# A change to a kernel

A Trainium2 kernel in raw Bass. Each change is traced through the code before it is run; then its result is given, and at the end why.

## The inputs

From the reference program:

~~~python
D_MODEL = 1024
BATCH = 1
SEQ = 512
DEPTH = 1
DEC_BATCH = 8
DEC_SEQ = 8
PAST_LEN = 4096
PAGE_SIZE = 128
EPS = 1e-6
D_FF = ((8 * D_MODEL // 3 + 127) // 128) * 128
GLA_WIDTH = D_MODEL // 2
GLA_HEADS = 4
GLA_DV = GLA_WIDTH // GLA_HEADS
GLA_DK = GLA_DV // 2
GLA_QK_WIDTH = GLA_HEADS * GLA_DK
GLA_GATE_RANK = 16
GLA_TAU = 16.0
GLA_CHUNK = 16
S5_WIDTH = D_MODEL - GLA_WIDTH
S5_P = 16
S5_GROUPS = S5_WIDTH // S5_P
S5_N = 64
S5_DT_MIN = 0.001
S5_DT_MAX = 0.1
MIX_WIDTH = GLA_WIDTH + S5_WIDTH
CROSS_HEADS = 4
CROSS_DH = D_MODEL // CROSS_HEADS
MEM_LEN = 256
IN_SIZES = (GLA_QK_WIDTH, GLA_QK_WIDTH, GLA_WIDTH, GLA_GATE_RANK, GLA_WIDTH, S5_WIDTH)
IN_WIDTH = sum(IN_SIZES)
SPLIT_POINTS = tuple(int(s) for s in np.cumsum(IN_SIZES)[:-1])
kernel_name = "hymba_gla_s5_macaron_decode_step"
~~~

The reference program's inputs, by name, type and shape:

~~~text
x_prompt: float32 [1, 512, 1024]
x_sample: float32 [8, 8, 1024]
state_gla: float32 [1, 8, 4, 64, 128]
state_s5_re: float32 [1, 8, 32, 64]
state_s5_im: float32 [1, 8, 32, 64]
cache_mem_k: float32 [1, 8, 256, 4, 256]
cache_mem_v: float32 [1, 8, 256, 4, 256]
mem_prompt: float32 [1, 256, 1024]
g_ffn1: float32 [1, 1024]
w_ffn1_gu: float32 [1, 1024, 5632]
w_ffn1_down: float32 [1, 2816, 1024]
g_mix: float32 [1, 1024]
w_in: float32 [1, 1024, 2064]
w_gla_gate: float32 [1, 16, 256]
b_gla_gate: float32 [1, 256]
g_gla_out: float32 [1, 128]
s5_lambda_re: float32 [1, 32, 64]
s5_lambda_im: float32 [1, 32, 64]
s5_log_dt: float32 [1, 32]
s5_b_re: float32 [1, 32, 64, 16]
s5_b_im: float32 [1, 32, 64, 16]
s5_c_re: float32 [1, 32, 16, 64]
s5_c_im: float32 [1, 32, 16, 64]
s5_d: float32 [1, 32, 16]
s5_w_glu: float32 [1, 32, 16, 16]
s5_b_glu: float32 [1, 32, 16]
w_out: float32 [1, 1024, 1024]
g_cross: float32 [1, 1024]
g_mem: float32 [1, 1024]
w_cq: float32 [1, 1024, 1024]
w_ckv: float32 [1, 1024, 2048]
w_co: float32 [1, 1024, 1024]
g_ffn2: float32 [1, 1024]
w_ffn2_gu: float32 [1, 1024, 5632]
w_ffn2_down: float32 [1, 2816, 1024]
g_final: float32 [1024]
~~~

## The kernel

This version passes the check below. Parts that the changes do not touch are left out, as marked.

~~~python
import math
from contextlib import ExitStack
import concourse.bass as bass
from concourse import mybir
F32 = mybir.dt.float32
F32R = mybir.dt.float32r
I32 = mybir.dt.int32
ALU = mybir.AluOpType
ACT = mybir.ActivationFunctionType
AX = mybir.AxisListType.X
P = 128
D = 1024
KD = D // P
TP, NB, BT = 512, 8, 8
TS = NB * BT
T = TP + TS
TH = T // 2
NT = (T + P - 1) // P
# ... lines 19 to 22 left out
H, DK, DV, RANK = 4, 64, 128, 16
# ... lines 24 to 38 left out
MW = 10752
C_ID, C_SCAN, C_MASK, C_CHUNK, C_BATCH = 0, P, P + T, P + T + 7 * CH, P + T + 7 * CH + C5P
C_END = C_BATCH + NB
G_FFN1, G_MIX, G_CROSS, G_FFN2, G_FINAL, G_MEM = range(6)
def hymba_kernel(nc, A, O, consts):
    with ExitStack() as ctx:
        def sb(name, shape, dt=F32):
            return ctx.enter_context(nc.sbuf_tensor(name, shape, dt))
        def alias(name, floats, dt=F32):
            with nc.sbuf_tensor(name, [P, floats], dt) as t:
                return t
        sems = {}
        def S(name):
            if name not in sems:
                sems[name] = ctx.enter_context(nc.semaphore(name))
            return sems[name]
        cst = sb("cst", [P, C_END])
        ident = cst[:, C_ID:C_ID + P]
# ... lines 57 to 77 stand in the diff
        gs, us, act = (gua[:, i, :] for i in range(3))
        mst = sb("mst", [P, 24])
        ARr = alias("ARr", 16 * T + MW, F32R)
        AR = sb("AR", [P, 16 * T + MW])
        PR = AR[:, 0:16 * T].rearrange("p (f t) -> p f t", t=T)
        MM = AR[:, 16 * T:16 * T + MW]
        def view(base, at, *dims):
            n = 1
            for d in dims:
                n *= d
            v = base[:, at:at + n]
            if len(dims) == 1:
                return v
            names = "abcd"[:len(dims)]
            return v.rearrange(f"p ({' '.join(names)}) -> p {' '.join(names)}",
                               **{k: d for k, d in zip(names[1:], dims[1:])})
        PS = ctx.enter_context(nc.psum_tensor("PS", [P, 8, 512], F32))
# ... lines 95 to 105 left out
        QP = view(Hs, 0, 2, T)
        KS = PR[:, 6:8, :]
        TOT = {1: zb, 2: gs.rearrange("p (f n) -> p f n", f=2), 4: view(MM, 10384, 2, T // 4), 8: view(MM, 8896, 2, T // 8),
               16: view(MM, 10672, 2, TP // 16), 32: view(MM, 9040, 2, TP // 32), 64: view(MM, 10736, 2, NCH)}
        vtok = view(MM, 4608, NT, H * DV)
        zg = gs[:]
        zt = sq[:]
        wgate = view(MM, 8896, H * DK)
        GATE_ROWS = (0, 32, 64, 112)
        bgate = view(MM, 9152, 2)
        ggla = view(MM, 9154, 1)
        wzg = view(MM, 9168, KD, RANK)
        Sall = view(Xs, 0, 2, NCH + 1, DV)
        S0 = view(Xs, 2304, 2, NB, DV)
        o_tok = view(Xs, 4352, 18, DV)
        ktok = view(Xs, 6912, NT, 2 * P)
        kem = view(Xs, 8192, NB, 2, DK)
# ... lines 123 to 129 stand in the diff
        tc = view(MM, 4608, G, C5P)
        sg = view(MM, 6656, G, C5P)
        sm = view(cst, C_SCAN, 15, G)
        x0 = view(MM, 9776, NB, G)
        s1 = view(MM, 10032, NB, G)
        bglu = view(MM, 10288, 4)
        Win = view(Hs, 0, G, P)
        TT = view(Hs, 4096, G, P)
        bU, bV, BV, Bb = (view(AR, 512 * i, G, P5) for i in range(4))
        cU, cV = (view(AR, 2048 + 512 * i, G, P5) for i in range(2))
        pr, pi = (view(AR, 3072 + 288 * i, G, L5 + 1) for i in range(2))
        prr, pir = (view(AR, 3648 + 256 * i, G, L5) for i in range(2))
        x0s = view(AR, 4160, NB, G)
        dd = AR[0:P5, 4416:4416 + G]
        prep = AR[:, 4448:5120]
        WT = view(AR, 5120, G, L5, P5)
        Kt = AR[0:P5, 5120:9216].rearrange("p (g j) -> p g j", g=G)
        ktmp = AR[0:P5, 0:G * P5].rearrange("p (g q) -> p g q", g=G)
        nat = view(MM, 5120, 4, P)
        nat2 = view(MM, 5632, 4, P)
        gnat = nat2[0:6 * KD, 2, :]
        x0n = view(MM, 6144, 2, P)
        x0sn = view(MM, 6400, 2, P)
        u2 = view(AR, 0, G, C5)
        UT = AR[0:C5, 8 * T:8 * T + 4096].rearrange("p (g s q) -> p g s q", g=G, s=L5)
        zin = view(Hs, 0, G, C5P)
        zz = view(Hs, 2048, G, C5P)
        dw_buf = [view(Hs, 8192 + 512 * i, 448) for i in range(2)]
        Y2 = Hs[0:C5, 0:4096].rearrange("p (t j) -> p t j", t=L5)
# ... lines 159 to 165 stand in the diff
        KVT = view(MM, 0, 16, M)
        KVN = view(MM, 4096, 2, 2 * D)
        VT = view(MM, 2048, 2, D)
        V_BANK = ((0, 2), (1, 2))
        mh = view(ARr, 8 * T, KD, M)
        ml = view(ARr, 0, KD, M)
        mnat = view(MM, 2048, 2, D)
        msq = view(MM, 0, D)
        mdiag = view(MM, 1024, 2, P)
        qT = PR[:, 0:8, :]
        PT = view(AR, 8 * T, H, 2, TP)
        KB = [view(Hs, 2048 * i, 2, D) for i in range(4)]
        KB += [view(Xs, 4096, 2, D), view(Xs, 6144, 2, D), KB[0], KB[1]]
        VB = [KB[2], KB[3], KB[4], KB[5], view(MM, 0, 2, D), view(MM, 2048, 2, D), view(AR, 2048, 2, D), KB[4]]
        KBT = [[view(Hs, 8192, 2, M), view(Hs, 8704, 2, M), view(AR, 8704, 2, M), view(MM, 10240, 2, M)],
               [view(Xs, 2048 + 512 * i, 2, M) for i in range(4)]]
        pp = view(Xs, 0, H, M)
        att = view(Xs, 1024, 16)
        os = view(Xs, 1040, 2, M)
        attd = view(Xs, 1552, 16)
        ppd = view(Xs, 8192, 2, M)
        qz = view(MM, 8192, KD, NB, 4 * BT)
        PTz = view(AR, 0, 2, H, NB, 4 * BT)
        ROWS = dict(prompt=(1, 2, 4, 5), decode=(3, 6))
        EXPS = dict(prompt=(4, 8, 13, 17), decode=(9, 18))
# ... lines 191 to 198 stand in the diff
        e1, e2, e4, e5 = (sq[:, i // 2, i % 2 * TH:i % 2 * TH + TH] for i in range(4))
        A11, A12, S1, S2, S4, A22, S3 = range(7)
        def operand(v, j, low):
            if j >= A22:
                return (xl if low else xh)[:, 0:HK, TH + P * (j - A22):TH + P * (j - A22 + 1)]
            return view(ARr, 16 * T + 1024 * (5 * (v % 2) + j) + 512 * low, HK, P)
        def operands(v, j, n, low):
            return view(ARr, 16 * T + 1024 * (5 * (v % 2) + j), n, 1024)[:, :, 512 * low:512 * low + 512]
        yy = PR[:, 0:8, :]
        YB = (4, 6, 0, 2, 4)
        LEAVE = (1, 3, 2, 4, 0)
        yo = view(MM, 0, NT, D)
        yst = view(MM, NT * D, 3, NT)
        xsq = gua.rearrange("p i t -> p (i t)")[:, 0:D]
        xdiag = sq[:, 0, :]
        xin = view(MM, 0, NT, D)
        row_means, roots, row_tmp = mst[:, 6:6 + NT], mst[:, 12:12 + NT], mst[:, 18:18 + NT]
# ... lines 216 to 223 left out
        def ffn(which):
            f0 = 0
            for i, nf in enumerate(FGROUPS):
# ... lines 227 to 241 left out
        sevens = {n for n, (g, i) in enumerate(blocks) if i >= g.get("seven", g["n"])}
# ... lines 243 to 275 left out
        g_scaled, g_act, hid, hid_hi, hid_lo = (S(n) for n in (
            "g_scaled", "g_act", "hid", "hid_hi", "hid_lo"))
        gla_out, s5_out, kv_out = S("gla_out"), S("s5_out"), S("kv_out")
        y_out = S("y_out")
        POINT = {name: i + 1 for names in (
            ("c_mm", "x0_mm", "kt_mm", "zg_mm", "z_mm", "s1_mm", "kvs_mm"),
            ("bb_ok", "tables_ok", "q_ok", "keep_ok", "ptz_zero"),
            ("ktd_ok", "wzg_ok", "zg_ok", "scan_ok", "s1_ok", "sp_ok", "s1o_ok", "qp_ok", "qm_ok", "oms_ok"))
            for i, name in enumerate(names)}
        def level_count(r):
            return 3 * r if r <= 4 else 12 + 2 * (r - 4)
        block = ctx.enter_context(nc.Block())
        class Mark:
            def __init__(self, eng):
                self.eng, self.n = eng, {}
            def __call__(self, ins, name, by=1):
                ins.then_inc(S(name), by)
# ... lines 293 to 299 stand in the diff
                e.dma_start(xin[:, 0:4, k * P:(k + 2) * P],
                            A["x_prompt"][0, :, k * P:(k + 2) * P].rearrange("(n p) d -> p n d", p=P)).then_inc(kb_in[k // 2], 16)
            def parameters(i):
                with nc.allow_non_contiguous_dma(reason="16-column rows of w_in, small parameters"):
                    if i == 1:
                        for a in range(2):
                            e.dma_start(nat2[0:G, 0, a * 64:(a + 1) * 64], A["s5_lambda_re"][0]).then_inc(S("d_s5"), 16)
                            e.dma_start(nat2[0:G, 1, a * 64:(a + 1) * 64], A["s5_lambda_im"][0]).then_inc(S("d_s5"), 16)
                        e.dma_start(sm[:, 0, :], A["s5_log_dt"].broadcast_to([P, G])).then_inc(S("d_s5"), 16)
                    if 2 <= i <= 3:
                        a = i - 2
                        part = A[("s5_b_re", "s5_b_im")[a]][0].rearrange("g n p -> n g p")
                        e.dma_start(bU[64 * a:64 * a + 64], part).then_inc(S("d_s5"), 16)
                        e.dma_start(bV[64 * (1 - a):64 * (1 - a) + 64], part).then_inc(S("d_s5"), 16)
                        e.dma_start(nat[:, :, 64 * a:64 * a + 64],
                                    A[("s5_c_re", "s5_c_im")[a]][0].rearrange("(j g) p n -> (g p) j n", j=4)).then_inc(S("d_s5"), 16)
                    if i == 4:
                        e.dma_start(dd, A["s5_d"][0].rearrange("g p -> p g")).then_inc(S("d_s5"), 16)
                        for a, nm in enumerate(("state_s5_re", "state_s5_im")):
# ... lines 319 to 364 left out
            for n in range(4, groups[W_O]["n0"] + 4):
# ... lines 366 to 384 left out
                if n == groups[KV]["n0"] + 5:
# ... lines 386 to 389 left out
                    for a, nm in enumerate(("re", "im")):
# ... lines 391 to 415 left out
            for m, j in enumerate(LEAVE):
# ... lines 417 to 422 left out
            e.wait_ge(y_out, 16 * NT)
        @block.gpsimd
        def _(e):
            e.memset(mean_d[:], 1.0 / D).then_inc(s_const, 1)
            e.memset(eps[:], EPS).then_inc(s_const, 1)
            e.memset(one[:], 1.0).then_inc(s_const, 1)
            e.memset(acc[:, T:], 0.0).then_inc(s_const, 1)
            e.memset(mst[:], 1.0).then_inc(s_const, 1)
            def sums(m):
# ... lines 432 to 434 left out
                e.memset(acc[:, 0:T], 0.0).then_inc(acc_zero, 1)
                e.wait_ge(acc_zero, m)
                for k in range(KD - 1 if m == 4 else KD):
# ... lines 438 to 440 left out
                    e.tensor_tensor(acc[:, 0:T], acc[:, 0:T], sq[:, k % 2, :], ALU.add).then_inc(acc_ready, 1)
# ... lines 442 to 536 left out
            def s5_tables():
# ... lines 538 to 558 left out
                for w in (1, 2, 4, 8, 16, 32):
                    ng = min(G, 512 // w)
                    for gg in (slice(g, g + ng) for g in range(0, G, ng)):
                        times(tc[:, gg, w:2 * w], sg[:, gg, w:2 * w], tc[:, gg, 0:w], sg[:, gg, 0:w], wide(cs, w)[:, gg], wide(sn, w)[:, gg],
                              view(AR, 0, ng, w), view(AR, 512, ng, w))
# ... lines 564 to 566 left out
            def plain_lows(i):
                for v in range(FIRST_UNIT[i], FIRST_UNIT[i + 1]):
# ... lines 569 to 573 left out
                    TTT(operand(v, A22, 1), raw[:, (n + 1) % 4, 512:1024].rearrange("p (k n) -> p k n", k=HK),
# ... lines 575 to 613 left out
            sums(3)
            for i in range(2, 5):
                plain_lows(i)
            sums(4)
        @block.tensor
        def _(e):
            mark = Mark(e)
            def mm(out, lhsT, rhs, start=True, stop=True, **kw):
                return e.matmul(out, lhsT, rhs, start=start, stop=stop, **kw)
            def dense(n, par, K, xa, xb, width=TH, parts=2, ready=None, inside=None, each=None, ahead=False):
                e.wait_ge(w_lo, seq(n) + 3)
                if not ahead:
                    e.wait_ge(ps_free, seq(n) + 1)
                b0 = 6 if ahead else 2 * par
                last = None
                for i in range(K):
# ... lines 630 to 636 stand in the diff
                                      start=(i == 0 and wi == 0), stop=(i == K - 1 and wi == 2))
                    if inside and i == inside[1]:
                        inside[0]()
                    if each:
                        each(i)
                last.then_inc(mm_done, 1)
            def dense_group(gi, xa, xb, ready=None, in_first=None, **kw):
                g = groups[gi]
                first = 0
                if ready or in_first:
                    first = 2
                    dense(g["n0"], 0, g["K"], xa, xb, ready=ready, inside=in_first and (in_first, KD - 3), **kw)
                    dense(g["n0"] + 1, 1, g["K"], xa, xb, **kw)
                for i in range(first, g["n"]):
                    dense(g["n0"] + i, i % 2, g["K"], xa, xb, **kw)
            def mean_squares(src, mean, b):
                mm(bank(b, 512), mean[:], src[:, 0:512])
                return mm(bank(b + 1, T - 512), mean[:], src[:, 512:T])
            def rms(m):
# ... lines 656 to 659 left out
                mean_squares(acc, mean_d, 4).then_inc(ss, 1)
            def spread_roots():
                for j in range(NT):
# ... lines 663 to 671 left out
            def turn_x(k):
# ... lines 673 to 677 left out
                for j in range(NT):
# ... lines 679 to 702 left out
                    last = e.transpose(bank(6, P, at=256 + j * P), x0sn[:, j, :], ident)
                last.then_inc(S("pe_points"), 1)
            def s5_matrices():
                e.wait_ge(S("s5_mat"), 24)
                for r in range(8):
                    if r >= 2:
                        e.wait_ge(S(("win_a", "s5_v")[r % 2]), r // 2)
                    for j in range(4):
                        last = e.transpose(bank(4 + r % 2, P, at=j * P), WT[:, 4 * r + j, :, :].rearrange("p s q -> p (s q)"), ident)
                    last.then_inc(S("win_mm"), 1)
                    if r == 1:
                        for i in range(8):
                            for q in range(4):
                                g = 8 * q + i
                                last = mm(PS[32 * q:32 * q + P5, 6 + i // 4, (i % 4) * P:(i % 4 + 1) * P], Bb[:, g, :],
                                          CA[:, g, 0:L5, :].rearrange("p j q -> p (j q)"), skip_group_check=True)
# ... lines 719 to 725 stand in the diff
            def unit(v):
                n, first, U = units[v], v in FIRST_UNIT, u_bank(v)
                lo, hi, lo_t, hi_t = slice(0, HK), slice(HK, KD), slice(0, TH), slice(TH, T)
                base = HK if v >= FIRST_FFN2 else 0
                e.wait_ge(S("lo_a"), 2 * v + 1)
                if v == 0:
                    e.wait_ge(S("prep_in"), 4)
                if first:
                    e.wait_ge(ps_free, seq(n) + 1)
                if v >= 2:
                    e.wait_ge(S("c_ok"), 2 * v - 2)
                product(v, A11, U, xh[:, lo, lo_t], xl[:, lo, lo_t])
                if first:
                    if v:
                        e.wait_ge(S("c_ok"), 2 * v - 1)
                    product(v, A12, 1, xh[:, hi, lo_t], xl[:, hi, lo_t])
# ... lines 742 to 746 left out
                e.wait_ge(S("t1_lo"), base + HK)
                product(v, S1, 2, tok_h[:, :, 0, :], tok_l[:, :, 0, :])
                if not first:
                    product(v, A12, 1, xh[:, hi, lo_t], xl[:, hi, lo_t])
                e.wait_ge(S("t_lo"), base + HK)
                e.wait_ge(S("e_ok"), 4 * v + 1)
                product(v, S2, U, tok_h[:, :, 2, :], tok_l[:, :, 2, :], begins=False)
                e.wait_ge(S("e_ok"), 4 * v + 2)
                product(v, S4, 2, xh[:, hi, hi_t], xl[:, hi, hi_t], begins=False)
                e.wait_ge(S("lo_a"), 2 * v + 2)
                product(v, A22, 3, tok_h[:, :, 3, :], tok_l[:, :, 3, :])
                e.wait_ge(S("e_ok"), 4 * v + 3)
                e.wait_ge(S("lo_s"), 2 * v + 2)
                product(v, S3, U, tok_h[:, :, 1, :], tok_l[:, :, 1, :], begins=False)
            def seven_group(i, within=None, each=None):
# ... lines 762 to 764 left out
                for b in range(KD):
# ... lines 766 to 769 left out
                    dense(groups[gi]["n0"] + b, b % 2, groups[gi]["K"], yh, yl, ready=(hid_lo, groups[gi - 1]["f0"]) if b == 0 else None,
# ... lines 771 to 773 left out
            dense(0, 0, KD, xh, xl, ready=(x_lo, 0), each=turn_next)
            e.wait_ge(x_ev[0], 4)
            e.wait_ge(x_ev[1], 4)
            dense(1, 1, KD, xh, xl)
            dense(2, 0, KD, xh, xl, inside=(spread_roots, 0), ahead=True)
            dense(3, 1, KD, xh, xl)
            parameters_turn()
            for n in range(4, 8):
                dense(n, n % 2, KD, xh, xl)
# ... lines 783 to 785 left out
            dense_group(4, xh, xl)
            dense_group(5, yh, yl, ready=(hid_lo, groups[4]["f0"]))
            s5_matrices()
            def gate_rank(k0):
# ... lines 790 to 792 left out
                for j in range(2):
                    for c in range(4):
                        k = k0 + c
                        pair = wzg[:, k - c // 3:k + 2 - c // 3, :].rearrange("p k r -> p (k r)")
                        last = mm(PS[32 * c:32 * c + 32, 6 + j, 0:TH], pair, h[:, k, j * TH:(j + 1) * TH],
# ... lines 798 to 828 left out
            def gate_products(i):
# ... lines 830 to 832 left out
                for j in range(2):
                    last = mm(bank(4 + 2 * i + j, TH), wgate[:, i * P:(i + 1) * P], zg[:, j * TH:(j + 1) * TH])
# ... lines 835 to 878 left out
            def glu(f):
                if f == 0:
# ... lines 881 to 883 left out
                    e.wait_ge(S("vtok_ok"), NT)
                if f >= 2:
                    e.wait_ge(S("sig_ok"), f - 1)
                for j in range(2):
                    last = mm(bank(4 + 2 * (f % 2) + j, TH), wglu[:, f, :], zT[:, f, j * TH:(j + 1) * TH])
# ... lines 889 to 924 left out
            for b in range(16):
                dense(n0 + b, b % 2, KD, xh, xl, ready=(x_lo, 8) if b == 0 else None,
# ... lines 927 to 957 left out
            def turn_k():
                e.wait_ge(S("lev_g"), 12)
                e.wait_ge(S("lev_ok"), level_count(5) + 2)
                for j in range(NT):
# ... lines 962 to 973 left out
            def chunk_states(f):
                e.wait_ge(S("ktok_ok"), NT)
                if f == 0:
                    e.wait_ge(S("lev_ok"), level_count(4))
                for c in range(NCH):
                    for hd, a in heads(f):
                        o0 = (c % 2) * CH
                        last = mm(PS[a:a + DK, state_bank(f, c), (c // 2) * DV:(c // 2 + 1) * DV],
                                  ktok[o0:o0 + CH, c // 2, hd * DK:(hd + 1) * DK],
                                  vtok[o0:o0 + CH, c // 2, hd * DV:(hd + 1) * DV])
                last.then_inc(S("kv_mm"), 1)
            def inside_chunks(hh):
# ... lines 986 to 988 left out
                for j in range(4):
                    for f in range(2):
                        for o0 in (0, CH):
                            at = (j % 2) * 2 * DV + f * DV
                            last = mm(PS[o0:o0 + CH, 4 + 2 * hh + j // 2, at:at + DV], SCp[o0:o0 + CH, 2 * f + hh, j, :],
                                      vtok[o0:o0 + CH, j, (2 * f + hh) * DV:(2 * f + hh + 1) * DV], start=at == 0,
                                      stop=(j == 0 and o0 == 0), skip_group_check=True)
                last.then_inc(S("oin_mm"), 1)
            def decode_outputs():
                e.wait_ge(S("st_ok"), NCH)
                for f in range(2):
                    for hd, a in heads(f):
                        mm(PS[a:a + TS, 3, f * DV:(f + 1) * DV], SCs[a:a + TS, f, :], vtok[a:a + TS, 4, f * DV:(f + 1) * DV],
# ... lines 1002 to 1004 left out
                for b in range(NB):
                    for f in range(2):
                        for hd, a in heads(f):
                            last = mm(PS[a:a + TS, 3, f * DV:(f + 1) * DV], QM[a:a + DK, f, b, :], S0[a:a + DK, f, b, :],
                                      start=False, stop=b == NB - 1, skip_group_check=True)
                last.then_inc(S("o_mm"), 1)
            def across_chunks():
                e.wait_ge(S("st_ok"), 2 * NCH)
                e.wait_ge(S("oin_mm"), 2)
                for jj in range(2):
                    for c in range(max(1, 4 * jj), 4 * jj + 4):
                        o0, j = (c % 2) * CH, c // 2
                        for f in range(2):
                            for hd, a in heads(f):
                                at = (j % 2) * 2 * DV + f * DV
                                last = mm(PS[o0:o0 + CH, 4 + 2 * (hd % 2) + jj, at:at + DV], QP[a:a + DK, f, c * CH:(c + 1) * CH],
# ... lines 1021 to 1035 left out
            def sample_products():
                e.wait_ge(S("kem_ok"), 1)
                for f in range(2):
                    for b in range(NB):
                        for hd, a in heads(f):
                            last = mm(PS[a:a + DK, 4 + 2 * f + b // 4, (b % 4) * DV:(b % 4 + 1) * DV],
                                      kem[a:a + TS, b, f, :], vtok[a:a + TS, 4, f * DV:(f + 1) * DV])
# ... lines 1043 to 1058 left out
            def memory_values(n, i):
                c, p = divmod(i - KD, 4)
                e.wait_ge(w_lo, seq(n) + 3)
                for j in range(2):
# ... lines 1063 to 1066 left out
                    for kk in range(2):
                        for wi, (w, x) in enumerate(((wh, mh), (wh, ml), (wl, mh))):
                            last = mm(bank(V_BANK[c][j], 512), x[:, 2 * p + kk, j * P:(j + 1) * P],
                                      w[:, i % 2, 512 * kk:512 * (kk + 1)],
                                      start=(p == 0 and kk == 0 and wi == 0), stop=(p == 3 and kk == 1 and wi == 2))
# ... lines 1072 to 1074 left out
            n0 = groups[KV]["n0"]
            for i in range(16):
                if i < KD:
                    dense(n0 + i, i % 2, KD, mh, ml, width=M, parts=1, ready=(S("memx_lo"), 0) if i == 0 else None)
                else:
                    memory_values(n0 + i, i)
                gated(i)
            n0 = groups[W_OUT]["n0"]
            MIXED = (4, 5, 6, 7, 0, 2, 1, 3)
            def mix_part(b, i0, i1):
                n = n0 + b
                if i0 == 0:
                    e.wait_ge(w_lo, seq(n) + 3)
                    e.wait_ge(ps_free, seq(n) + 1)
                    if b == 0:
                        e.wait_ge(S("v_ok"), 3)
# ... lines 1091 to 1097 stand in the diff
                if i1 == KD:
                    last.then_inc(mm_done, 1)
            mix_part(0, 0, 4)
            turn_decode_output()
            turn_outputs(0)
            turn_outputs(1)
            e.wait_ge(S("og_ok"), 1)
            mix_part(1, 0, 4)
            mix_part(0, 4, KD)
            sample_products()
            mix_part(1, 4, KD)
            for i in range(2, KD):
                dense(n0 + i, i % 2, KD, yh, yl)
            def turn_kv(r):
                if r >= 4:
                    return
                if r >= 2:
# ... lines 1115 to 1119 left out
            dense(n0, 0, KD, xh, xl, ready=(x_lo, 16), inside=(lambda: rms(2), KD - 3))
            dense(n0 + 1, 1, KD, xh, xl)
            e.wait_ge(ps_free, seq(n0) + 3)
            for i in range(2, groups[W_Q]["n"]):
                dense(n0 + i, i % 2, KD, xh, xl, each=turn_kv if i == 2 else None)
# ... lines 1125 to 1236 left out
            dense_group(W_O, yh, yl, ready=(S("pv_lo"), 0))
# ... lines 1238 to 1254 left out
            dense(n0, 0, KD, xh, xl, ready=(x_lo, 24), inside=(lambda: rms(3), KD - 3))
            dense(n0 + 1, 1, KD, xh, xl)
# ... lines 1257 to 1260 left out
            for j in range(NT):
                mm(bank(1, 1, at=j), acc[:, j * P:(j + 1) * P], mean_d[:, 0:1], start=j == 0, stop=False, skip_group_check=True)
# ... lines 1263 to 1267 left out
            for j in range(NT):
# ... lines 1269 to 1280 left out
        def _(e):
            mark = Mark(e)
            def conv(n):
# ... lines 1284 to 1288 left out
                e.activation(wh[:, n % 2, 0:K * P], raw[:, n % 4, 0:K * P], ACT.Copy).then_inc(w_hi, 1)
# ... lines 1290 to 1301 left out
            def norm_in(m, i, par):
# ... lines 1303 to 1307 left out
                if m < 4:
                    e.activation(chunk(xh, k), chunk(h, k), ACT.Copy,
                                 scale=gains[:, gain_of[m], bass.ds(k, 1)]).then_inc(x_hi, 1)
                e.activation(sq[:, par, :], chunk(h, k), ACT.Square).then_inc(sq_ready, 1)
                if m == 4 and k < KD - 1:
                    e.activation(chunk(yy, k), chunk(h, k), ACT.Copy,
                                 scale=gains[:, G_FINAL, bass.ds(k, 1)]).then_inc(S("yy_ok"), 1)
            def rms(m):
# ... lines 1316 to 1319 left out
                mark(e.activation(R[:], us[:] if m == 3 else bank(4, T), ACT.Ln, bias=eps[:]), "act_own")
# ... lines 1321 to 1332 left out
            def high_last(v):
# ... lines 1334 to 1341 left out
                e.activation(operand(v, A22, 0), raw[:, n % 4, 512:1024].rearrange("p (k n) -> p k n", k=HK),
# ... lines 1343 to 1345 left out
            def tokens_high(k, base=0):
                kk = k % HK
                if k < HK:
                    e.wait_ge(S("t_sum"), base + kk + 1)
                    e.activation(tok_h[:, kk, 0, :], tok_f[:, kk, 0, :], ACT.Copy).then_inc(S("t_hi"), 1)
                else:
                    e.wait_ge(S("t_sum"), base + HK + 3 * kk + 3)
                    e.activation(tok_h[:, kk, 1:4, :], tok_f[:, kk, 1:4, :], ACT.Copy).then_inc(S("t_hi"), 1)
            def keep(v, done, out, b, **kw):
                e.wait_ge(S("pr_done"), 7 * v + done)
                e.activation(out, bank(b, TH), ACT.Copy, **kw).then_inc(S("e_ok"), 1)
# ... lines 1357 to 1373 left out
            def hidden_high(v):
                e.wait_ge(hid, before(v) + 1)
                e.activation(yh[:, tile_of(v), :], us[:], ACT.Copy).then_inc(hid_hi, 1)
            def hidden(i, n, par, g):
# ... lines 1378 to 1380 left out
                else:
                    e.wait_ge(hid, i + (g["f0"] + 1))
                    e.activation(chunk(yh, i), us[:], ACT.Copy).then_inc(hid_hi, 1)
            def second_half_high():
                e.wait_ge(S("kept_ok"), 2)
                for i in range(2):
                    e.activation(xh[:, 2 * i:2 * i + 2, TH:T], kept[i], ACT.Copy).then_inc(S("kept_ok"), 1)
            def seven_group(i):
# ... lines 1389 to 1392 left out
                for b in range(KD):
# ... lines 1394 to 1403 left out
                    if i == 4:
                        if b == KD - 1:
                            mark(e.activation(mst[:, 5:6], eps[:], ACT.Sqrt), "act_own")
# ... lines 1407 to 1411 left out
            def first_norm(m):
# ... lines 1413 to 1417 left out
                e.activation(roots, mst[:, 0:NT], ACT.Sqrt, bias=eps[:], scale=1.0 / D).then_inc(rt, 1)
# ... lines 1419 to 1422 left out
            mark(e.activation(mst[:, 5:6], eps[:], ACT.Copy), "act_own")
            for i, name in enumerate(("g_ffn1", "g_mix", "g_cross", "g_ffn2", "g_final", "g_mem")):
# ... lines 1425 to 1429 left out
            for k in range(KD):
                xt = bank(2 + 2 * (k % 3), T)
                e.wait_ge(S("x_tr"), k + 1)
                e.activation(xh[:, k, :], xt, ACT.Copy, scale=gains[:, G_FFN1, k:k + 1]).then_inc(x_hi, 1)
# ... lines 1434 to 1443 left out
            mark(e.activation(mst[:, 5:6], eps[:], ACT.Sqrt), "act_own")
# ... lines 1445 to 1449 left out
            for k in range(HK):
                gained(k, G_FFN1)
            e.wait_ge(S("xg_ok"), HK)
            for i in range(2):
                e.activation(kept[i], xg[:, 2 * i:2 * i + 2, TH:T], ACT.Copy).then_inc(S("kept_ok"), 1)
            hidden(0, 0, 0, groups[0])
            for k in range(HK):
# ... lines 1457 to 1474 left out
            e.wait_ge(S("t_lo"), HK)
# ... lines 1476 to 1503 left out
            def beside(b):
# ... lines 1505 to 1527 left out
                elif b == 9:
                    e.wait_ge(S("pe_points"), POINT["z_mm"])
                    for i in range(2):
                        mark(e.activation(zb[:, i, :].rearrange("p (a t) -> p a t", a=2), PS[:, 4 + 2 * i:6 + 2 * i, 0:TH], ACT.Identity,
# ... lines 1532 to 1534 left out
                    mark(e.activation(zt, zt, ACT.Ln, bias=one[:]), "ln_ok")
# ... lines 1536 to 1539 left out
                elif b == 12:
                    e.wait_ge(S("y_mm"), 8)
                    e.dma_start(mnat, A["mem_prompt"][0].rearrange("(j p) d -> p j d", p=P)).then_inc(S("mem_in"), 16)
                    for s, tiles, part in ((0, (), ()), (2, (0, 1), ()), (4, (2, 3), (0,)), (6, (4,), (1,))):
                        e.wait_ge(S("zt_mm"), s + 1)
                        e.activation(zT[:, :, s::L5], bank(4, 4, C5), ACT.Copy).then_inc(S("zt_a"), 1)
                        for j in tiles:
                            w = H * DV if j < 4 else 2 * DV
# ... lines 1548 to 1552 left out
                    e.activation(mst[:, 2:4], mst[:, 0:2], ACT.Sqrt, bias=eps[:], scale=1.0 / D).then_inc(S("mrt"), 1)
                elif b == 13:
                    def mixed(f):
                        e.wait_ge(S("so_ok"), f + 1)
                        e.activation(yh[:, 4 + f, :], sog[f % 2], ACT.Copy).then_inc(S("mix_hi"), 1)
                    e.wait_ge(S("dve_points"), POINT["sp_ok"])
                    for f in range(4):
# ... lines 1560 to 1562 left out
                        e.activation(sig[f % 2].rearrange("p (a t) -> p a t", a=2), PS[:, 4 + 2 * (f % 2):6 + 2 * (f % 2), 0:TH], ACT.Sigmoid,
# ... lines 1564 to 1584 left out
            def gated(i):
# ... lines 1586 to 1588 left out
                elif i == 7:
                    for j in range(1, NT):
                        keys_by_token(j)
                elif i == 8:
                    e.wait_ge(S("ktok_ok"), NT)
# ... lines 1594 to 1596 left out
                elif i == 11:
                    for m, B in enumerate((4, 0, 2, 1, 3)):
                        part = slice(4 * B, min(4 * B + 4, 18))
                        e.wait_ge(S("o_mm"), m + 1)
                        e.activation(osq[:, part, :], bank(3 if B == 4 else 4 + B, part.stop - part.start, DV), ACT.Square).then_inc(S("osq_ok"), 1)
                    mark(e.activation(mst[:, 5:6], eps[:], ACT.Sqrt), "act_own")
                elif i == 12:
                    e.wait_ge(S("dve_points"), POINT["oms_ok"])
                    e.activation(oroot, oms, ACT.Sqrt, bias=eps[:]).then_inc(S("ort"), 1)
                elif i in (14, 15):
                    for m in range(2 * i - 28, 2 * i - 26):
                        hd = (0, 2, 1, 3)[m]
                        e.wait_ge(S("og_ok"), m + 2)
                        e.activation(yh[:, hd, :], og[:, hd, :], ACT.Copy).then_inc(S("mix_hi"), 1)
# ... lines 1611 to 1623 left out
                    e.wait_ge(S("v_mm"), c + 1)
                    e.activation(VT[:, 0, 512 * c:512 * (c + 1)], bank(V_BANK[c][0], 512), ACT.Copy).then_inc(S("v_ok"), 1)
                    conv(n0 + i + 2)
                    e.wait_ge(mm_done, seq(n0 + i) + 3)
                    e.activation(VT[:, 1, 512 * c:512 * (c + 1)], bank(V_BANK[c][1], 512), ACT.Copy).then_inc(S("v_ok"), 1)
                    e.wait_ge(S("v_ok"), 2 * c + 2)
                    e.sem_inc(ps_free, 1)
                else:
                    conv(n0 + i + 2)
                    e.wait_ge(mm_done, seq(n0 + i) + 3)
                    e.sem_inc(ps_free, 1)
                if i < 14:
                    gated(i)
            gated(14)
            gated(15)
            def norm2(i, n, par):
# ... lines 1640 to 1646 stand in the diff
                                    Snew[:, f, :, :]).then_inc(gla_out, 16)
                e.wait_ge(ps_free, seq(n) + 3)
                norm_in(2, i, par)
            group(W_OUT, norm2)
            def keep_memory(i, n, par):
                if n == groups[W_Q]["n0"]:
                    for j in range(2):
                        e.activation(KVN[:, j, D:2 * D], VT[:, j, :], ACT.Copy).then_inc(S("v_nat"), 1)
                if n == groups[W_Q]["n0"] + 3:
                    e.wait_ge(S("nat_ok"), 4)
                    e.wait_ge(S("v_nat"), 2)
                    for j in range(2):
                        for a, nm in enumerate(("mem_k", "mem_v")):
                            e.dma_start(O[nm][0, 0, j * P:(j + 1) * P].rearrange("m h d -> m (h d)"),
                                        KVN[:, j, a * D:(a + 1) * D]).then_inc(kv_out, 16)
            group(W_Q, keep_memory, hook=lambda: rms(2))
# ... lines 1663 to 1680 left out
            def values_high(f):
# ... lines 1682 to 1684 left out
                e.activation(yh[:, f, 0:TP], bank(4 + f % 2, TP), ACT.Copy).then_inc(S("pv_hi"), 1)
# ... lines 1686 to 1702 left out
            def decode_high(c):
                e.wait_ge(S("ost_mm"), c + 1)
                e.activation(yh[:, :, TP + 32 * c:TP + 32 * c + 32].rearrange("p (h f) t -> p f h t", f=2),
# ... lines 1706 to 1713 left out
            for k in range(KD):
                conv(n0 + k + 2)
                if k:
                    tokens_high(k - 1, base=4 * HK)
                e.wait_ge(ps_free, seq(n0 + k) + 3)
                norm_in(3, k // 2, k % 2)
                if k < HK:
# ... lines 1721 to 1724 left out
            tokens_high(KD - 1, base=4 * HK)
# ... lines 1726 to 1728 left out
            e.wait_ge(S("t_lo"), 2 * HK)
# ... lines 1730 to 1733 left out
            e.activation(yst[:, 0, :], bank(1, NT), ACT.Sqrt, bias=eps[:]).then_inc(rt, 1)
            e.wait_ge(S("yst_ok"), 1)
            for m, j in enumerate(LEAVE):
# ... lines 1737 to 1742 left out
        def _(e):
# ... lines 1744 to 1750 left out
            def conv(n):
# ... lines 1752 to 1755 left out
                TTT(wl[:, n % 2, 0:K * P], raw[:, n % 4, 0:K * P], wh[:, n % 2, 0:K * P].bitcast(F32), ALU.subtract).then_inc(w_lo, 1)
# ... lines 1757 to 1774 left out
            def halves(b):
                return PS[:, b:b + 2, 0:TH]
            def two(ap):
                return ap.rearrange("p (a t) -> p a t", a=2)
            def norm_in(m, i, par):
                k = i * 2 + par
                if m < 4:
                    e.wait_ge(x_hi, i * 2 + (8 * m + par + 1))
                    STT(chunk(xl, k), chunk(h, k), gains[:, gain_of[m], bass.ds(k, 1)], chunk(xh, k).bitcast(F32),
# ... lines 1784 to 1791 left out
            def rms(m):
                if m == 0:
                    e.wait_ge(S("xsq_ok"), NT)
                    own(TSC(row_means, mst[:, 0:NT], 1.0 / D, None, ALU.mult))
                    e.wait_ge(rt, 1)
                    inverse(roots, row_means, row_tmp, "dve_own")
                    for j in range(NT):
# ... lines 1799 to 1848 left out
            def tokens_low(k, base=0):
                kk = k % HK
                e.wait_ge(S("t_hi"), base + k + 1)
                if k < HK:
                    TTT(tok_l[:, kk, 0, :], tok_f[:, kk, 0, :], tok_hf[:, kk, 0, :], ALU.subtract).then_inc(S("t1_lo"), 1)
                else:
                    TTT(tok_l[:, kk, 1:4, :], tok_f[:, kk, 1:4, :], tok_hf[:, kk, 1:4, :], ALU.subtract).then_inc(S("t_lo"), 1)
            def token_sums(k, which=G_FFN1):
                kk, gain = k % HK, gains[:, which, k:k + 1]
                if k == HK:
                    mark.n["t_sum"] = HK if which == G_FFN1 else 5 * HK
                if k < HK:
                    e.wait_ge(S("xg_ok"), k + (1 if which == G_FFN1 else HK + 1))
                    TTT(tok_f[:, k, 0, :], xg[:, k, 0:TH], xg[:, k, TH:T], ALU.subtract).then_inc(S("t_sum"), 1)
                else:
                    mark(STT(tok_f[:, kk, 1, :], h[:, k, TH:T], gain, xg[:, kk, TH:T], ALU.mult, ALU.subtract), "t_sum")
                    mark(STT(tok_f[:, kk, 2, :], tok_f[:, kk, 1, :], -1.0, xg[:, kk, 0:TH], ALU.mult, ALU.subtract), "t_sum")
                    STT(tok_f[:, kk, 3, :], h[:, k, 0:TH], gain, tok_f[:, kk, 2, :], ALU.mult, ALU.add).then_inc(S("t_sum"), 1)
                    mark.n["t_sum"] += 1
            def finish(v):
                e.wait_ge(S("pr_done"), 7 * v + 7)
                e.wait_ge(S("e_ok"), 4 * v + 4)
                TTT(two(us[:]), two(sq[:, 1, :]), bank(u_bank(v), TH)[:, None, :].broadcast_to([P, 2, TH]), ALU.subtract).then_inc(S("c_ok"), 1)
# ... lines 1872 to 1875 left out
            def hidden_low(v):
# ... lines 1877 to 1879 left out
                TTT(yl[:, f, :], us[:], yh[:, f, :].bitcast(F32), ALU.subtract).then_inc(hid_lo, 1)
# ... lines 1881 to 1917 left out
            def second_half_low():
                e.wait_ge(S("kept_ok"), 4)
                for i in range(2):
                    TTT(xl[:, 2 * i:2 * i + 2, TH:T], kept[i], xh[:, 2 * i:2 * i + 2, TH:T].bitcast(F32), ALU.subtract).then_inc(S("kept_ok"), 1)
            def plain_low(i, n, par, g):
                if par:
                    e.wait_ge(hid, i + (g["f0"] + 1))
                    e.wait_ge(hid_hi, i + (g["f0"] + 1))
                    TTT(chunk(yl, i), us[:], chunk(yh, i).bitcast(F32), ALU.subtract).then_inc(hid_lo, 1)
# ... lines 1927 to 2007 left out
            for k in range(KD):
# ... lines 2009 to 2012 left out
                STT(xl[:, k, :], h[:, k, :] if k % 2 == 0 else xt, gains[:, G_FFN1, k:k + 1], xh[:, k, :].bitcast(F32),
# ... lines 2014 to 2022 left out
            for n in range(8):
# ... lines 2024 to 2029 left out
                if n == 0:
                    for k in range(HK):
                        token_sums(k)
                elif n == 1:
                    for k in range(HK):
# ... lines 2035 to 2067 left out
            def rotate(r):
# ... lines 2069 to 2072 left out
                p1, p2 = view(Hs, 896 * r, n, C5P), view(Hs, 896 * r + n * C5P, n, C5P)
# ... lines 2074 to 2089 left out
            def beside(b):
                if b == 3:
                    e.wait_ge(S("cst_in"), 48)
                    e.wait_ge(S("pe_points"), POINT["zg_mm"])
                    point(TTT(two(zg), PS[:, 6:8, 0:TH], two(R[:]), ALU.mult), POINT["zg_ok"])
# ... lines 2095 to 2125 left out
                elif b == 12:
# ... lines 2127 to 2129 left out
                    for s in range(1, L5, 2):
                        e.wait_ge(S("zt_mm"), s + 1)
                        mark(CP(zT[:, :, s::L5], bank(5, 4, C5)), "zt_ok")
# ... lines 2133 to 2137 left out
                elif b == 13:
                    def mixed(f):
                        e.wait_ge(S("mix_hi"), 1 + f)
                        mark(TTT(yl[:, 4 + f, :], sog[f % 2], yh[:, 4 + f, :].bitcast(F32), ALU.subtract), "mix_ok")
                    for f in range(4):
                        e.wait_ge(S("sig_ok"), f + 1)
                        mark(TTT(sog[f % 2], zT[:, f, :], sig[f % 2], ALU.mult), "so_ok")
# ... lines 2145 to 2191 left out
            def chunk_states(f):
                e.wait_ge(S("kv_mm"), f + 1)
                for c in range(NCH):
                    part = PS[:, (1 + 2 * (c % 2), 6 + c % 2)[f], (c // 2) * DV:(c // 2 + 1) * DV]
# ... lines 2196 to 2203 left out
            def output_sums():
                for m, B in enumerate((4, 0, 2, 1, 3)):
                    e.wait_ge(S("osq_ok"), m + 1)
                    own(e.tensor_reduce(oss[:, part_of(B)], osq[:, part_of(B), :], AX, ALU.add))
                point(TSC(oms, oss, 1.0 / DV, None, ALU.mult), POINT["oms_ok"])
            def outputs_normed():
                e.wait_ge(S("ort"), 1)
                inverse(oroot, oms, otmp, "dve_own")
                for B in (4, 0, 1, 2, 3):
                    part = part_of(B)
                    w = part.stop - part.start
                    TTT(o_tok[:, part, :], bank(3 if B == 4 else 4 + B, w, DV), oroot[:, part][:, :, None].broadcast_to([P, w, DV]),
                        ALU.mult).then_inc(S("on_ok"), 1)
            def split_mix(m):
                hd = (0, 2, 1, 3)[m]
                e.wait_ge(S("mix_hi"), 5 + m)
                TTT(yl[:, hd, :], og[:, hd, :], yh[:, hd, :].bitcast(F32), ALU.subtract).then_inc(S("mix_ok"), 1)
# ... lines 2221 to 2231 left out
            def gated(i):
# ... lines 2233 to 2238 left out
                if i == 4:
                    for f in range(2):
                        diagonal = QM[:, f, :, :].rearrange("p b t -> p (b t)")
                        last = CP(bass.AP(diagonal.tensor, diagonal.offset, [diagonal.ap[0], [TS + BT, NB], [1, BT]]),
# ... lines 2243 to 2258 left out
                    gated(i)
                elif i == 14:
                    gated(13)
            gated(14)
            gated(15)
            def sample_states(k):
                e.wait_ge(S("pe_points"), POINT["kvs_mm"])
                f, b0 = k // 2, (k % 2) * 4
                for b in range(b0, b0 + 4):
                    STT(Snew[:, f, b, :], S0[:, f, b, :], TOT[8][:, f, TP // BT + b:TP // BT + b + 1],
                        PS[:, 4 + 2 * f + b // 4, (b % 4) * DV:(b % 4 + 1) * DV], ALU.mult, ALU.add).then_inc(S("snew_ok"), 1)
            n0 = groups[W_OUT]["n0"]
            for i in range(KD):
                n = n0 + i
                e.wait_ge(mm_done, seq(n) + 3)
                if i == 0:
# ... lines 2275 to 2282 stand in the diff
                def body(i, n, par):
                    f = i * 2 + (f0 + par)
                    TTT(two(chunk(PR, f)), halves(2 * par), two(R[:]), ALU.mult).then_inc(ps_free, 1)
                return body
            def keep_memory(i, n, par):
                if n == groups[W_Q]["n0"] + 1:
                    for r in range(4):
                        e.wait_ge(S("nat_mm"), r + 1)
                        mark(CP(KVN[:, r // 2, (r % 2) * 512:(r % 2 + 1) * 512], bank(6 + r % 2, 512)), "nat_ok")
            e.wait_ge(gla_out, 64)
            group(W_Q, proj(0), hook=lambda: rms(2), after=keep_memory)
            def prompt_max(r):
                e.wait_ge(S("s_mm"), r + 1)
                own(e.tensor_reduce(att[:, 0:4], bank(0, H, M), AX, ALU.max))
                mark(TSC(att[:, 4:8], att[:, 0:4], -(CD ** -0.5), None, ALU.mult), "mx_ok")
            def prompt_probs(r):
# ... lines 2299 to 2327 left out
            def values_low(f):
                e.wait_ge(S("pv_hi"), f + 1)
                mark(TTT(yl[:, f, 0:TP], bank(4 + f % 2, TP), yh[:, f, 0:TP].bitcast(F32), ALU.subtract), "pv_lo")
# ... lines 2331 to 2333 left out
            def decode_low(c):
                e.wait_ge(S("pvs_hi"), c + 1)
                tt = slice(TP + 32 * c, TP + 32 * c + 32)
                mark(TTT(yl[:, :, tt].rearrange("p (h f) t -> p f h t", f=2), bank(2 + c, 2, H, 32),
                         yh[:, :, tt].bitcast(F32).rearrange("p (h f) t -> p f h t", f=2), ALU.subtract), "pvs_lo")
# ... lines 2339 to 2405 left out
            inverse(yst[:, 0, :], bank(1, NT), yst[:, 1, :], "yst_ok")
            for m, j in enumerate(LEAVE):
# ... lines 2408 to 2414 left out
_OUTS = [("y_p", (1, TP, D)), ("y_s", (NB, BT, D)), ("gla_p", (1, 1, H, DK, DV)), ("s5_re_p", (1, 1, G, N5)),
         ("s5_im_p", (1, 1, G, N5)), ("mem_k", (1, 1, M, H, CD)), ("mem_v", (1, 1, M, H, CD)),
         ("gla_s", (1, NB, H, DK, DV)), ("s5_re_s", (1, NB, G, N5)), ("s5_im_s", (1, NB, G, N5))]
# ... lines 2418 to 2448 left out
~~~

## The check

Each version is built for the chip and then run in the instruction-level simulator with its race detector on. The run must end, and the outputs must be finite and agree with the reference within bounds. A version can fail by a data race, a semaphore race, a deadlock, NaN or inf, wrong values, a read of memory that it has not written, or a refusal by the build. The simulator fills memory that was never written with NaN and refuses most reads of bytes that still belong to an earlier tile.

## Change 1, to the kernel above

~~~diff
--- before.py
+++ after.py
@@ -57,21 +57,21 @@
         level_mask = cst[:, C_MASK:C_MASK + 7 * CH].bitcast(I32).rearrange("p (l t) -> p l t", l=7)
         chunk_keep = cst[:, C_CHUNK:C_CHUNK + C5P]
         batch_rows = cst[:, C_BATCH:C_BATCH + NB]
-        eps = sb("eps", [P, 1])
         mean_d = sb("mean_d", [P, P])
         gains = sb("gains", [P, 6, KD])
+        eps = sb("eps", [P, 1])
+        one = sb("one", [P, 1])
         h = sb("h", [P, KD, T])
         Xs = alias("Xs", 2 * KD * T)
-        xh = sb("xh", [P, KD, T], F32R)
-        xl = sb("xl", [P, KD, T], F32R)
+        xx = sb("xx", [P, KD, 2, T], F32R)
+        xh, xl = xx[:, :, 0, :], xx[:, :, 1, :]
         Hs = alias("Hs", 2 * KD * T)
-        yh = sb("yh", [P, KD, T], F32R)
-        yl = sb("yl", [P, KD, T], F32R)
+        yx = sb("yx", [P, KD, 2, T], F32R)
+        yh, yl = yx[:, :, 0, :], yx[:, :, 1, :]
         raw = sb("raw", [P, 4, KD * P])
-        one = sb("one", [P, 1])
+        acc = sb("acc", [P, NT * P])
         wh = sb("wh", [P, 2, KD * P], F32R)
         wl = sb("wl", [P, 2, KD * P], F32R)
-        acc = sb("acc", [P, NT * P])
         sq = sb("sq", [P, 2, T])
         R = sb("R", [P, T])
         gua = sb("gua", [P, 3, T])
@@ -123,7 +123,7 @@
         QM = view(MM, 9168, 2, NB, TS)
         SCp = view(MM, 7168, H, 4, CH)
         SCs = view(MM, 8192, 2, CH)
-        osq = view(Hs, 4608, 18, DV)
+        osq = view(Hs, 2 * T, 18, DV)
         oss, oms, oroot, otmp = (view(MM, 10304 + 20 * i, 18) for i in range(4))
         og = view(AR, 4 * T, H, T)
         CA = view(MM, 0, G, L5 + 1, P5)
@@ -159,7 +159,7 @@
         XS = view(AR, 12 * T, G, C5)
         keep5 = view(AR, 12 * T, G, C5P)
         wglu = view(Hs, 8704, 4, P)
-        zT = view(Hs, 4608, 4, T)
+        zT = view(AR, 0, 4, T)
         sig, sog = (view(MM, 1280, T), us), (gs, act)
         s1o = view(MM, 8448, 3, P)
         Snew = view(AR, 4 * T, 2, NB, DV)
@@ -191,8 +191,9 @@
         TURNS = dict(prompt=(1, 2, 3, 5), decode=(4, 6))
         HK, PLAIN = KD // 2, {(1, 0): 4, (2, 0): 1, (1, 2): FGROUPS[2]}
         xg = view(MM, 7168, HK, T)
-        tok_h, tok_l = view(ARr, 0, HK, 4, TH), view(ARr, 8 * T, HK, 4, TH)
-        tok_hf, tok_f = tok_h.bitcast(F32), view(AR, 8 * T, HK, 4, TH)
+        tok_h, tok_l = (view(ARr, 0, 4, 2 * HK, TH).rearrange("p i (k s) t -> p k i s t", s=2)[:, :, :, s, :] for s in range(2))
+        tok_hf = tok_h.bitcast(F32)
+        tok_f = view(AR, 0, 4, 2 * HK, TH).rearrange("p i (k s) t -> p k i s t", s=2)[:, :, :, 1, :]
         kept = [view(acc, 0, 2, TH), view(cst, C_SCAN + 15 * G, 2, TH)]
         sum3 = view(MM, 10240, HK, P)
         sums124 = bank(4, 3, HK * P)
@@ -293,7 +294,7 @@
                 self.n[name] = self.n.get(name, 0) + by
                 self.eng.wait_ge(S(name), self.n[name])
         def chunk(t, k):
-            return t[:, bass.ds(k, 1), :].rearrange("p a t -> p (a t)")
+            return t[:, k, :]
         @block.sync
         def _(e):
             def load_x(k):
@@ -630,7 +631,7 @@
                     k = i
                     if ready:
                         e.wait_ge(ready[0], ready[1] + i + 1)
-                    for wi, (w, x) in enumerate(((wh, xa), (wh, xb), (wl, xa))):
+                    for wi, (w, x) in enumerate(((wl, xa), (wh, xa), (wh, xb))):
                         for j in range(parts):
                             last = mm(bank(b0 + j, width), w[:, par, k * P:(k + 1) * P],
                                       x[:, k, j * width:(j + 1) * width],
@@ -719,7 +720,7 @@
                         last.then_inc(S("pe_points"), 1)
             def product(v, j, b, x_h, x_l, begins=True):
                 for k in range(HK):
-                    for wi, (low, x) in enumerate(((0, x_h), (0, x_l), (1, x_h))):
+                    for wi, (low, x) in enumerate(((1, x_h), (0, x_h), (0, x_l))):
                         last = mm(bank(b, TH), operand(v, j, low)[:, k, :], x[:, k, :], start=begins and k == 0 and wi == 0,
                                   stop=k == HK - 1 and wi == 2, skip_group_check=True)
                 last.then_inc(S("pr_done"), 1)
@@ -1091,7 +1092,7 @@
                 for i in range(i0, i1):
                     k = MIXED[i]
                     e.wait_ge(S("mix_ok"), i + 1)
-                    for wi, (w, x) in enumerate(((wh, yh), (wh, yl), (wl, yh))):
+                    for wi, (w, x) in enumerate(((wl, yh), (wh, yh), (wh, yl))):
                         for j in range(2):
                             last = mm(bank(2 * b + j, TH), w[:, b, k * P:(k + 1) * P], x[:, k, j * TH:(j + 1) * TH],
                                       start=(i == 0 and wi == 0), stop=(i == KD - 1 and wi == 2))
@@ -1640,7 +1641,7 @@
                 k = 2 * i + par
                 if k == 0:
                     e.wait_ge(gla_out, 32)
-                if k == 4:
+                if k == 2:
                     e.wait_ge(S("snew_ok"), 2 * NB)
                     for f in range(2):
                         e.dma_start(O["gla_s"][0, :, 2 * f:2 * f + 2].rearrange("b q d e -> (q d) b e"),
@@ -2275,8 +2276,9 @@
                     e.wait_ge(ps_free, seq(n) + 2)
                 STT(two(h[:, i, :]), halves(2 * (n % 2)), 1.0, two(h[:, i, :]), ALU.mult, ALU.add).then_inc(ps_free, 1)
                 conv(n + 2)
-                if i < 4:
-                    sample_states(i)
+                if i < 2:
+                    sample_states(2 * i)
+                    sample_states(2 * i + 1)
                 e.wait_ge(ps_free, seq(n) + 3)
                 norm_in(2, i // 2, i % 2)
             def proj(f0):
~~~

### Trace

**Step 1. The hunks.**
1. Allocation: `eps`, `one`, `acc` move; `xh/xl` become halves of `xx [P,KD,2,T]`, `yh/yl` halves of `yx`. The aliases `Xs`, `Hs` now cover interleaved chunks.
2. `osq`: Hs 4608 → Hs 1152, 18×128 floats.
3. `zT`: Hs 4608 → AR 0, 4×T.
4. `tok_h/tok_l/tok_f`: interleaved in ARr/AR 0..9216.
5. `chunk` indexes `t[:, k, :]`.
6. `dense`, `product`, `mix_part`: term order becomes (low, high), (high, high), (high, low).
7. ScalarE `norm2`: the `gla_s` DMA from `Snew` moves from k == 4 to k == 2 (`snew_ok`, `gla_out`).
8. VectorE: `sample_states` runs two per trip for i < 2 (banks 4–7, `snew_ok`, `pe_points`).

**Step 2. New offsets.** T = 576, TH = 288. Old: `yh[k]` = Hs 576k, `yl[k]` = 4608+576k. New: `yh[k]` = 1152k..1152k+576, `yl[k]` = 1152k+576..1152k+1152. The same holds for Xs. Chunks 0–3 fill 0..4608 and chunks 4–7 fill 4608..9216. The buffer sizes are unchanged. `one` and `acc` now precede other tensors differently, and each alias still directly precedes its tensor.

**Step 3. `chunk` and term order.** k is a Python integer, so `t[:, k, :]` is a [P, T] row with unit step. `start=(i == 0 and wi == 0)` still marks the first matmul. The first term now reads `wl`, and `e.wait_ge(w_lo, seq(n) + 3)` stands before the loop. In `product`, low operands are read first; `lo_a`, `e_ok` and `lo_s` waits precede each whole call, so the order inside changes only rounding.

**Step 4. Tokens.** `view(ARr, 0, 4, 8, 288)` spans 9216 floats. Element (k, i, s) lies at 2304i + (2k+s)·288. `tok_l` and `tok_f` both take s = 1, so the in-place relation survives. Slices `[:, kk, 1:4, :]` have step 2304, well under the 16-bit limit, and `[:, :, i, :][:, k, :]` is contiguous. The total range 0..9216 equals the old union. Individually `tok_f` now reaches AR 288..; its first-write guards are in left-out lines.

**Step 5. `zT` at AR 0..2304.** Why move it? At b == 13, `yh[:, 4 + f]` and `yl[:, 4 + f]` now occupy 4608..9216, which covers the old `zT`. In AR, `u2 = view(AR, 0, G, C5)` starts at 0; with G = 32 and C5 = T/8 = 72 it spans 0..2304, the same bytes. Are the writes to `zT` ordered after the readers of `u2`? ScalarE writes after `y_mm >= 8` and `zt_mm`; VectorE after `zt_mm`. `u2` feeds the S5 products that lead to `Y2`, then to the `zt_mm` transposes. The readers of `u2` are left out, so this is not settled by printed lines. `KS = PR[:, 6:8]` (3456..4608) and `og` (2304..4608) lie outside. `ml = view(ARr, 0, KD, M)` covers 0..2048 and is written after the `mem_in` load issued at b == 12; its writer and its waits are left out. `PR` chunks 0..3, if they hold projected q/k at b == 12/13, would be overwritten; the `proj` offsets for this group are left out.

**Step 6. `wglu` at Hs 8704..9216.** Old: overlaps `yl[7]` (8640..9216). New: `yl[7]` = 1152·7+576 = 8640..9216, identical. `yh[7]` = 8064..8640 ends below 8704. `dw_buf` 8192..8640 is newly under `yh[7]`, written at mixed(3) after `so_ok` 4, downstream of all S5 work.

**Step 7. `QP` and `osq`.** `QP` = Hs 0..1152: now `yh[0]` and `yl[0]`; before, `yh[0]` and `yh[1]`. `osq` = 1152..3456, that is chunks 1 and 2. The old place 4608..6912 would now clobber live `yh[4..5]`, so the move is needed. `osq` begins where `QP` ends. Its writes wait `o_mm`; its reads in `output_sums` precede `oms_ok`. Writes `yh[:, hd]` wait `og_ok`, downstream of `ort`, which waits `oms_ok`. `yl[:, hd]` waits `mix_hi >= 5 + m`, so it follows that chain. `yl[0]` over `QP` follows `o_mm` through the same chain. Readers and writers are separated by `osq_ok`, `oms_ok`, `og_ok`.

**Step 8. Xs scratch against norm2.** `S0` = Xs 2304..4352, read by `sample_states`. Old: `xh[4..7]`, hence the k == 4 wait. New: chunk 2 begins at 2304 and chunk 3 ends at 4608. ScalarE's `xh[2]` write follows `wait_ge(snew_ok, 2*NB)` at k == 2; all 16 increments attach to the STTs. VectorE's `xl[2]` waits `x_hi`, hence follows too. Chunks 0, 1 = 0..2304 = `Sall` (2·9·128 = 2304): `xh[0]` follows `gla_out >= 32`, `xl[0]`, `xl[1]` follow `x_hi`. `kem` 8192..9216 now lies under `xh[7]` (8064..8640) and `xl[7]`; written at k = 7, after `snew_ok`, after `kvs_mm`. `o_tok` 4352..6656 and `ktok` 6912..8192 are read by TensorE before `mix_part(0, 4, KD)` completes or, at latest, before later blocks whose `mm_done` gates those chunks.

**Step 9. Deadlock in the moved waits?** VectorE i = 0: waits `mm_done` of block 0, adds, increments `ps_free`, `conv(n+2)`, then `sample_states(0)` waits `kvs_mm`, as before. `sample_products` needs `kem_ok` only and follows `mix_part(0, 4, KD)`. i = 1 finishes k = 2, 3, giving `snew_ok` = 16. ScalarE waits for it at k = 2. VectorE's path up to there needs `x_hi` for k = 0 and `w_hi` for blocks n0+2, n0+3, which ScalarE issues before `norm2` at k = 2 if `group` converts two ahead, as the printed loops do. No cycle forms. `gla_out` still reaches 64; the wait at 32 comes at k == 0, before the new DMAs issue.

**Step 10. Attention scratch, unchanged views.** `KB[0..3]` Hs 0..8192, `KBT[0]` 8192..9216, `pp`, `KB[4..5]`, `ppd` in Xs. Xs views lie in the x range either way, and x is dead after W_Q. In Hs, `values_high(f)` writes `yh[:, f, 0:TP]`. Old: `yh` stayed within 0..4608 and `yl` within 4608..9216; new: both spread over 0..9216. Since old high and low writes together already covered all of KB[0..3], those buffers had to be consumed before; only the per-chunk order shifts. `KBT[0][0]` at 8192 was under `yl[6]`, now under `yh[7]`. `VB[0]` = Hs 4096..6144 was first touched by `yl[0]`, now by chunk 3, later. `yl[0]` at 576 follows `pv_hi` 1, hence `yh[0]`, in the same `KB[0]`. The loads and waits here are left out.

**Step 11. `operand(v, A22)` and `kept`.** These slice `xh/xl[:, 0:HK, TH+…]` by name, step 1152, and S5 scratch `Win`, `TT`, `zin` cover Hs wholly, live when y is dead.

**Step 12. Weighing.** No printed line gives a fault. Every relocated view matches the new interleave. The riskiest new access is `zT` at AR 0, shared with `u2` and `ml`; its printed guards are `wait_ge(S("y_mm"), 8)` and `wait_ge(S("zt_mm"), s + 1)`, and the `ml` side is not printed. Next is `xh[2]` over `S0`, closed by `wait_ge(S("snew_ok"), 2 * NB)` at k == 2. A pass is forecast, with a data race around `zT` as the main residual risk.

Verdict before the run: it passes the check (chance of passing: 62 in 100).

### Result

The version passed the check. It also gave the right result on a Trainium2 chip.

## Why change 1 passed

A near version read memory that it had not written, or went out of bounds:

~~~text
RuntimeError: Attempt to read data for sbuf tensor AR (id: 25) accessed memory that's potentially conflicting with
  - ARr (line 48, 
~~~

From that version to this one:

~~~diff
--- before.py
+++ after.py
@@ -193,5 +193,6 @@
         xg = view(MM, 7168, HK, T)
         tok_h, tok_l = (view(ARr, 0, 4, 2 * HK, TH).rearrange("p i (k s) t -> p k i s t", s=2)[:, :, :, s, :] for s in range(2))
-        tok_hf, tok_f = (view(AR, 0, 4, 2 * HK, TH).rearrange("p i (k s) t -> p k i s t", s=2)[:, :, :, s, :] for s in range(2))
+        tok_hf = tok_h.bitcast(F32)
+        tok_f = view(AR, 0, 4, 2 * HK, TH).rearrange("p i (k s) t -> p k i s t", s=2)[:, :, :, 1, :]
         kept = [view(acc, 0, 2, TH), view(cst, C_SCAN + 15 * G, 2, TH)]
         sum3 = view(MM, 10240, HK, P)
~~~

The weakest place was the token block. The change interleaves high and low halves in the same 9216 floats, which are reachable under two names, `AR` (F32) and its alias `ARr` (F32R). `tokens_high` writes the high halves through `tok_h`, a view of `ARr`. `tokens_low` reads them back as `tok_hf`. The line that keeps this right is `tok_hf = tok_h.bitcast(F32)`: the read stays on the tensor that wrote the bytes.

The near version built `tok_hf` from `view(AR, 0, 4, 2 * HK, TH)` with s = 0. The addresses are the same, but the name is `AR`. The message reports a read "for sbuf tensor AR" conflicting with `ARr`. It names no instruction, but the two versions differ only in `tok_hf`, so the refused read goes through it; its printed reads are in `tokens_low`.

The deciding rule comes from the message: most reads under one name are refused while the bytes belong to the other tensor. `tok_f` stays on `AR` safely: `token_sums` writes it under `AR`, and `tok_l` overwrites it through `ARr` only in the `tokens_low` instruction that reads it.

Both forms address identical bytes, so the refusal is likely checker only; the near version on a chip is not run.

The trace in hindsight. No step decided the real risk: step 4 checked the layout and in-place `tok_l`/`tok_f` but never asked under which name `tok_hf` reads. Steps 7 and 8 closed the `osq` move and the `S0` overlap.

Step 10 is false in "`KBT[0]` 8192..9216": only its first two views lie there in Hs, the other two are in `AR` and `MM`. Step 11 is false in two places: `kept` is two views of `acc` and `cst`, not slices of `xh/xl`, and `Win`, `TT` and `zin` do not cover Hs wholly, since they reach only 8192 of its 9216 floats.

Step 5 gave G = 32 and C5 = 72 without showing their definitions, which are left out; `S5_GROUPS` and the 4096 floats of `UT` bear them out. Steps 4, 5, 8, 9 and 10 rested on left-out lines. The pass settles the `zT` doubts over `u2`, `ml` and `PR` for this run, and the deadlock question.

To carry over. When views over an F32/F32R aliased pair are rebuilt, check that each read uses the tensor name that last wrote those bytes; a `bitcast` of the writer's view keeps the name, a fresh view of the alias does not.
